# A change to a kernel

A Trainium2 kernel in Tile for eight cores. Each change is traced through the code before it is run; then its result is given, and at the end why.

## The inputs

From the reference program:

~~~python
D_MODEL = 1024
BATCH = 1
SEQ = 512
DEPTH = 2
CHUNK = 64
N_MIXERS = 2
EPS = 1e-6
A_HEADS = 16
A_HEAD_DIM = 64
A_KV_HEADS = 2
A_GROUP = A_HEADS // A_KV_HEADS
A_WINDOW = 128
A_WINDOW_CHUNKS = A_WINDOW // CHUNK
ROPE_THETA = 500000.0
ROPE_DIM = A_HEAD_DIM // 4
A_Q_COLS = A_HEADS * A_HEAD_DIM
A_KV_COLS = A_KV_HEADS * A_HEAD_DIM
A_IN_COLS = A_Q_COLS + 2 * A_KV_COLS
R_HEADS = 4
R_QK_DIM = D_MODEL // R_HEADS
R_V_DIM = 2 * D_MODEL // R_HEADS
R_ROT_BASE = 10000.0
R_QK_COLS = R_HEADS * R_QK_DIM
R_V_COLS = R_HEADS * R_V_DIM
R_IN_COLS = 2 * R_QK_COLS + 2 * R_V_COLS
D_FF = 2816
CONV_WIDTH = 3
N_A_LAYERS = (DEPTH + 1) // 2
N_B_LAYERS = DEPTH // 2
kernel_name = "hybrid_swa_sink_retention_convffn"
_drawn_inputs = setup_float32
def setup_float32(seed: int = 0) -> dict:
    key = jax.random.key(0)
    ks = jax.random.split(key, 14)
    f32 = jnp.float32
    def w(k, shape, fan_in):
        return jax.random.normal(k, shape, f32) * (fan_in ** -0.5)
    return {
        "x": jax.random.normal(ks[0], (BATCH, SEQ, D_MODEL), f32),
        "norm1_g": 1.0 + 0.02 * jax.random.normal(ks[1], (DEPTH, D_MODEL), f32),
        "norm2_g": 1.0 + 0.02 * jax.random.normal(ks[2], (DEPTH, D_MODEL), f32),
        "attn_w_qkv": w(ks[3], (N_A_LAYERS, D_MODEL, A_IN_COLS), D_MODEL),
        "attn_w_o": w(ks[4], (N_A_LAYERS, A_Q_COLS, D_MODEL), A_Q_COLS),
        "attn_q_gain": 1.0 + 0.02 * jax.random.normal(ks[5], (N_A_LAYERS, A_HEAD_DIM), f32),
        "attn_k_gain": 1.0 + 0.02 * jax.random.normal(ks[6], (N_A_LAYERS, A_HEAD_DIM), f32),
        "attn_sinks": 0.5 * jax.random.normal(ks[7], (N_A_LAYERS, A_HEADS), f32),
        "ret_w_in": w(ks[8], (N_B_LAYERS, D_MODEL, R_IN_COLS), D_MODEL),
        "ret_w_o": w(ks[9], (N_B_LAYERS, R_V_COLS, D_MODEL), R_V_COLS),
        "ffn_w_up": w(ks[10], (DEPTH, D_MODEL, 2 * D_FF), D_MODEL),
        "ffn_conv_w": w(ks[11], (DEPTH, CONV_WIDTH, 1, 2 * D_FF), CONV_WIDTH),
        "ffn_conv_b": 0.01 * jax.random.normal(ks[12], (DEPTH, 2 * D_FF), f32),
        "ffn_w_down": w(ks[13], (DEPTH, D_FF, D_MODEL), D_FF),
    }
def setup_float32(seed=0):
    import zlib
    import numpy as np
    out = dict(_drawn_inputs(seed))
    spreads = {}
    factors = {'attn_q_gain': 8.0,
     'attn_k_gain': 8.0,
     'attn_sinks': 8.0,
     'ffn_conv_b': 4.667,
     'norm2_g': 2.923}
    for name, (base, spread) in spreads.items():
        noise = np.random.default_rng([zlib.crc32(name.encode()), seed]).standard_normal(out[name].shape)
        drawn = base * np.exp(spread * noise) if base else spread * noise
        out[name] = __import__('jax').numpy.asarray(drawn.astype(out[name].dtype))
    for name, factor in factors.items():
        out[name] = (out[name] * factor).astype(out[name].dtype)
    return out
def setup_inputs():
    return {k: jnp.asarray(v).astype(jnp.bfloat16) for k, v in setup_float32(0).items()}
~~~

## The kernel

This version passes the check below.

~~~python
import math
import numpy as np
import concourse.bass as bass
from concourse import mybir
BF = mybir.dt.bfloat16
F32 = mybir.dt.float32
F16 = mybir.dt.float16
ALU = mybir.AluOpType
AF = mybir.ActivationFunctionType
AX = mybir.AxisListType
P = 128
T = 512
D = 1024
NH = 2
TH = T // NH
KT = D // P
EPS = 1e-6
C = 8
FF = 2816
FS = FF // C
MP = [128, 128, 96]
SL = [8, 8, 6]
ALL = ("core_a", "core_b", "hbm")
def input_shard_spec():
    return {
        "attn_w_o": (None, None, ALL),
        "ret_w_o": (None, None, ALL),
        "ffn_w_down": (None, None, ALL),
    }
def _host_tables():
    import ml_dtypes
    f = np.float32
    bf = ml_dtypes.bfloat16
    pos = np.arange(T, dtype=f)
    inv = np.power(f(500000.0), -np.arange(8, dtype=f) * f(2.0) / f(16.0)).astype(f)
    ang = pos[:, None] * inv[None, :]
    ca, sa = np.cos(ang).astype(f), np.sin(ang).astype(f)
    arot = np.concatenate([ca, ca, -sa, sa], axis=1)
    arot = arot.reshape(4, P, 32).transpose(1, 0, 2).reshape(P, 128)
    inv = np.power(f(10000.0), -np.arange(128, dtype=f) * f(2.0) / f(256.0)).astype(f)
    ang = inv[:, None] * pos[None, :]
    rc, rs = np.cos(ang), np.sin(ang)
    ident = np.eye(P, dtype=f)
    pairs = np.zeros((P, 4), f)
    for r in range(C):
        pairs[r, r // 2] = 1
    cb = np.concatenate([ident, np.ones((P, P), f), pairs], axis=1).astype(bf)
    rr = np.concatenate([rc, rs], axis=1).astype(bf)
    lg = np.log1p(-np.power(f(2.0), f(-5.0) - np.arange(4, dtype=f))).astype(f)
    s = np.arange(P)[:, None]
    t = np.arange(T)[None, :]
    ok = (s // 64) <= (t // 64)
    dec = np.where(ok[None], np.exp(lg[:, None, None] * np.abs(t - s)[None].astype(f)), 0.0) / 16.0
    cb = np.concatenate([np.ascontiguousarray(cb).view(f), arot.astype(f)], axis=1)
    return cb, rr, dec.astype(f)
def kernel(tc, ins, outs):
    nc = tc.nc
    out = outs[0]
    x = ins["x"]
    cb_np, rr_np, dec_np = _host_tables()
    cb_d = nc.inline_tensor(cb_np, name="cb_tab")
    rr_d = nc.inline_tensor(rr_np, name="rr_tab")
    dec_d = nc.inline_tensor(dec_np, name="dec_tab")
    sp, ac = nc.sync, nc.scalar
    V, A, PE, G = nc.vector, nc.scalar, nc.tensor, nc.gpsimd
    pid_s = sp.partition_id()
    pid_a = ac.partition_id()
    from contextlib import ExitStack
    es = ExitStack()
    with es:
        ET = mybir.EngineType
        es.enter_context(tc.manual_schedule(engines={ET.PE, ET.DVE, ET.Activation, ET.Pool}))
        cp = es.enter_context(tc.sbuf_pool(name="cp", bufs=1))
        wk = es.enter_context(tc.sbuf_pool(name="wk", bufs=2))
        early_cm = tc.sbuf_pool(name="early", bufs=1)
        ea = early_cm.__enter__()
        pm = es.enter_context(tc.psum_pool(name="pm", bufs=5))
        pst = es.enter_context(tc.psum_pool(name="pst", bufs=2))
        pw = es.enter_context(tc.psum_pool(name="pw", bufs=1))
        def ct(name, shape, dt=BF, tag=None):
            return cp.tile(shape, dt, name=name, tag=tag or name)
        def et(name, shape, dt=BF, bufs=2):
            return ea.tile(shape, dt, name=name, tag=name, bufs=bufs)
        def mm(o, l, r, st, sp_):
            PE.matmul(o, l, r, start=st, stop=sp_)
        wz = ct("wz", [P, 512])
        V.memset(wz[:], 0.0)
        wps = pw.tile([P, 512], F32, name="warm")
        def warm(n, w=512):
            ps = wps
            for _ in range(n):
                mm(ps[:, 0:w], wz[:, 0:P], wz[:, 0:w], True, True)
        xt = [et(f"xt{i}", [P, D], bufs=1) for i in range(4)]
        wq = et("wq", [P, KT, 256], bufs=1)
        wo = ct("wo", [P, KT, P])
        cbf = ct("cb", [P, 258], F32)
        cb = cbf[:, 0:130].bitcast(BF)
        rr = ct("rr", [P, 2, T])
        dec = ct("dec", [P, T], F32)
        xown = ct("xown", [P, 4, P])
        wup = [[ct(f"wup0{ab}", [P, KT, FS]) for ab in range(2)], None]
        wdn = [ct("wdn0", [P, 22, P]), None]
        wri = [ct(f"wri{n}", [P, KT, 256]) for n in range(4)]
        wro = ct("wro", [P, 16, P])
        grow = ct("grow", [10, P])
        grow2 = ct("grow2", [3, P])
        crow = ct("crow", [16, FS])
        gcol = ct("gcol", [P, 2], F32)
        grot = ct("grot", [P, 2, 32], F32)
        arg = ct("arg", [P, 4, 2, 32], F32)
        sk = ct("sk", [P, 2])
        ident = cb[:, 0:128]
        ones = cb[:, 128:256]
        pairs = cb[0:8, 256:260]
        arot = cbf[:, 130:258].rearrange("p (t c) -> p t c", c=32)
        sp.dma_start(out=cbf[:], in_=cb_d[:, :])
        sp.dma_start(out=grow[0:8, :], in_=ins["norm1_g"][0, :].rearrange("(k c) -> k c", c=P))
        for i in range(2):
            sp.dma_start(out=xt[i][:], in_=x[0, i * P:(i + 1) * P, :])
        wqd = ins["attn_w_qkv"]
        kv_a = pid_a // 4
        ac.dma_start(out=wq[:, :, 0:128], in_=wqd[0, :, bass.ds(pid_a * 128, 128)].rearrange("(k p) c -> p k c", p=P))
        ac.dma_start(out=wq[:, :, 128:192], in_=wqd[0, :, bass.ds(kv_a * 64 + 1024, 64)].rearrange("(k p) c -> p k c", p=P))
        sp.dma_start(out=wq[:, :, 192:256], in_=wqd[0, :, bass.ds((pid_s // 4) * 64 + 1152, 64)].rearrange("(k p) c -> p k c", p=P))
        sp.dma_start(out=xt[2][:], in_=x[0, 2 * P:3 * P, :])
        for a, nm_ in enumerate(("attn_q_gain", "attn_k_gain")):
            sp.dma_start(out=grow[8 + a:9 + a, :].rearrange("o (e d) -> o e d", e=2),
                         in_=ins[nm_][0:1, :].unsqueeze(1).broadcast_to([1, 2, 64]))
        sp.dma_start(out=xt[3][:], in_=x[0, 3 * P:4 * P, :])
        sp.dma_start(out=sk[:], in_=ins["attn_sinks"][0:1, bass.ds(pid_s * 2, 2)].broadcast_to([P, 2]))
        for ab in range(2):
            c_ = bass.ds(pid_s * FS + ab * FF, FS)
            sp.dma_start(out=crow[ab * 6:ab * 6 + 6, :], in_=ins["ffn_conv_w"][:, :, 0, c_].rearrange("l t c -> (l t) c"))
            sp.dma_start(out=crow[12 + ab * 2:14 + ab * 2, :], in_=ins["ffn_conv_b"][:, c_])
        sp.dma_start(out=grow2[0:2, :], in_=ins["norm2_g"][0:2, bass.ds(pid_s * 128, 128)])
        sp.dma_start(out=grow2[2:3, :], in_=ins["norm1_g"][1:2, bass.ds(pid_s * 128, 128)])
        sp.dma_start(out=wo[:], in_=ins["attn_w_o"][0].rearrange("(p k) c -> p k c", p=P))
        sp.dma_start(out=xown[:], in_=x[0, :, bass.ds(pid_s * 128, 128)].rearrange("(t p) c -> p t c", p=P))
        def load_up(l):
            for ab in range(2):
                sp.dma_start(out=wup[l][ab][:],
                             in_=ins["ffn_w_up"][l, :, bass.ds(pid_s * FS + ab * FF, FS)].rearrange("(k p) c -> p k c", p=P))
        def load_down(l):
            src = ins["ffn_w_down"][l].rearrange("(r q) c -> r q c", r=C)
            for j in range(3):
                sp.dma_start(out=wdn[l][:, 8 * j:8 * j + SL[j], :],
                             in_=src[:, j * P:j * P + MP[j], :].rearrange("r (p a) c -> r p a c", p=16))
        wrd = ins["ret_w_in"]
        hd_s = pid_s // 2
        def gate(dst, src):
            G.tensor_copy(dst, src)
        def load_ri(n, src=None):
            if src is not None:
                gate(wri[n][0:1, 0, 0:1], src)
            off = [hd_s * 256, hd_s * 256 + 1024, pid_s * 256 + 2048, pid_s * 256 + 4096][n]
            sp.dma_start(out=wri[n][:], in_=wrd[0, :, bass.ds(off, 256)].rearrange("(k p) c -> p k c", p=P))
        def load_rd(src):
            gate(rr[0:1, 0, 0:1], src)
            gate(dec[0:1, 0:1], src)
            sp.dma_start(out=rr[:], in_=rr_d[:, :].rearrange("p (a t) -> p a t", a=2))
            sp.dma_start(out=dec[:], in_=dec_d[bass.ds(hd_s, 1), :, :].rearrange("o p t -> (o p) t"))
        def load_ro(src):
            gate(wro[0:1, 0, 0:1], src)
            sp.dma_start(out=wro[:], in_=ins["ret_w_o"][0].rearrange("(k p) c -> p k c", p=P))
        load_up(0)
        load_ri(1)
        load_ri(0)
        load_down(0)
        warm(11)
        tg = pm.tile([P, 16], BF, name="mm")
        PE.transpose(tg[:, 0:8], grow[0:8, :], ident[0:8, 0:8])
        gc1 = ct("gc1", [P, 8], F32)
        V.tensor_copy(gc1[:], tg[:, 0:8])
        nsk = ct("nsk", [P, 2], F32)
        skf = ct("skf", [P, 2], F32)
        mhalf = ct("mhalf", [P, 3], F32)
        V.memset(mhalf[:], -0.5)
        mexp = ct("mexp", [P, 2, 2], F32)
        V.memset(mexp[:, 0, :], -0.5)
        V.memset(mexp[:, 1, :], -1.0)
        mexp8 = ct("mexp8", [P, 8], F32)
        V.memset(mexp8[:], -0.5)
        epsD = ct("epsD", [P, 2], F32)
        V.memset(epsD[:, 0:1], D * EPS)
        V.memset(epsD[:, 1:2], 512 * EPS)
        dg = [ct("dg0", [P, 3, 3, P]), None]
        wqs = et("wqs", [P, KT, 256], F16, bufs=1)
        id16 = ct("id16", [P, P], F16)
        go = ct("go", [P, NH, KT, TH])
        gx = [ct("gx0", [P, NH, C, TH]), ct("gx1", [P, NH, C, TH]), None]
        gst = [ct(f"gst{i}", [C, NH, TH]) for i in range(4)]
        gh = [ct("gh0", [P, NH, 22, TH], tag="gh"), None]
        late = {}
        groups = [list(range(8))]
        cc = None
        sems = []
        def open_cc(shared, n):
            nonlocal cc
            cm = tc.collective(replica_groups=groups, shared_outs=shared, sems=n)
            cc = cm.__enter__()
            sems[:] = list(cc.sems)
            return cm
        cm1 = open_cc([go[:], gx[0][:], gx[1][:], gst[0][:], gst[1][:], gh[0][:]], 16)
        def send(dst, src, pat, **kw):
            s = sems.pop(0)
            inc = cc.remote_dma_broadcast_einops(dst, src, remote_sem=s, repeat=pat, **kw)
            return s, inc, dst
        def recv(tok):
            s, inc, dst = tok
            cc.wait_inc(s, inc, acquire=[dst])
        xT = et("xT", [P, KT, T], bufs=1)
        qkT = et("qkT", [P, 2, T], F16, bufs=1)
        Vo = et("Vo", [P, 4, 64], bufs=1)
        Ve = et("Ve", [P, 5, 64], bufs=1)
        V.memset(Ve[:, 0, :], 0.0)
        x1 = ct("x1", [P, T], F32, tag="x1")
        x2 = ct("x2", [P, T], F32)
        x3b = ct("x3b", [P, T])
        u = [ct("u0", [P, 6, T + 2], tag="u"), None]
        V.memset(u[0][:, :, 0:2], 0.0)
        kr = ct("kr", [P, 2, T])
        vr = ct("vr", [P, 4, 256])
        g32 = ct("g32", [P, 3], F32)
        cw = ct("cw", [P, 3, 16], F32)
        ss = et("ss", [P, 4], F32, 1)
        rsv = et("rsv", [P, 4], F32, 1)
        sqs = [et(f"sq{i}", [P, 3, 65], F32, 1) for i in range(4)]
        r3s = [et(f"r3{i}", [P, 3], F32, 1) for i in range(4)]
        qbs = [et("qb", [P, 2, 4, 64], F16) for _ in range(2)]
        pqs, trs = {}, {}
        def x_sq(tt):
            junk = et("junk", [P, D], BF, 1)
            A.activation(junk[:], xt[tt][:], AF.Square, accum_out=ss[:, tt:tt + 1])
        def x_tr(tt):
            tr = pm.tile([P, KT, P], BF, name="mm")
            for k in range(KT):
                PE.transpose(tr[:, k, :], xt[tt][:, k * P:(k + 1) * P], ident)
            trs[tt] = tr
        def x_ev(tt, eng):
            (A.copy if eng is A else V.tensor_copy)(xT[:, :, tt * P:(tt + 1) * P], trs[tt][:])
        def x_st(tt):
            G.tensor_scalar(sqs[tt][:, :, 64:65], ss[:, tt:tt + 1].unsqueeze(1).broadcast_to([P, 3, 1]), 64 * EPS / D, 64 * EPS * EPS, ALU.mult, ALU.add)
        def x_rs(tt):
            G.tensor_scalar(rsv[:, tt:tt + 1], ss[:, tt:tt + 1], 1.0 / D, EPS, ALU.mult, ALU.add)
            G.tensor_tensor(rsv[:, tt:tt + 1], rsv[:, tt:tt + 1], mhalf[:, 0:1], ALU.pow)
        def at_qkv(tt):
            pq = pm.tile([P, 256], F32, name="mm")
            for k in range(KT):
                mm(pq[:], xT[:, k, tt * P:(tt + 1) * P], wqs[:, k, :], k == 0, k == KT - 1)
            pqs[tt] = pq
        def n_sq(tt):
            A.activation(sqs[tt][:, :, 0:64], pqs[tt][:, 0:192].rearrange("p (a d) -> p a d", d=64), AF.Square)
        def n_v(tt):
            A.mul(Vo[:, tt, :], pqs[tt][:, 192:256], rsv[:, tt:tt + 1])
        def n_ve(tt):
            G.tensor_copy(Ve[0:64, tt, :], Vo[0:64, tt, :])
            G.tensor_copy(Ve[64:128, tt + 1, :], Vo[64:128, tt, :])
        def n_red(tt):
            V.tensor_reduce(r3s[tt][:], sqs[tt][:], AX.X, ALU.add)
            G.tensor_tensor(r3s[tt][:], r3s[tt][:], mhalf[:], ALU.pow)
        rts = {}
        def n_qb(tt):
            h, i = tt // 2, tt % 2
            pq, qb, r3 = pqs[tt], qbs[h], r3s[tt]
            V.tensor_tensor(qb[:, i, 0:2, :], pq[:, 0:128].rearrange("p (a d) -> p a d", d=64),
                            r3[:, 0:2].unsqueeze(2).broadcast_to([P, 2, 64]), ALU.mult)
            V.tensor_scalar(qb[:, i, 2:4, :], pq[:, 128:192].unsqueeze(1).broadcast_to([P, 2, 64]), r3[:, 2:3], None, ALU.mult)
        def n_t(tt):
            h, i = tt // 2, tt % 2
            qb = qbs[h]
            t1 = et("t1", [P, 4, 16], F32)
            t2 = et("t2", [P, 4, 16], F32)
            q4 = qb[:, i, :, :].rearrange("p (a e) d -> p a e d", e=2)
            ar = lambda c, n: arg[:, tt, :, c:c + n].unsqueeze(2).broadcast_to([P, 2, 2, n])
            v4 = lambda t, c, n: t[:, :, c:c + n].rearrange("p (a e) d -> p a e d", e=2)
            V.tensor_tensor(v4(t1, 0, 16), q4[:, :, :, 0:16], ar(0, 16), ALU.mult)
            V.tensor_tensor(v4(t2, 0, 8), q4[:, :, :, 8:16], ar(16, 8), ALU.mult)
            V.tensor_tensor(v4(t2, 8, 8), q4[:, :, :, 0:8], ar(24, 8), ALU.mult)
            rts[tt] = (t1, t2)
        def n_add(tt):
            t1, t2 = rts[tt]
            V.tensor_tensor(qbs[tt // 2][:, tt % 2, :, 0:16], t1[:], t2[:], ALU.add)
        def s_tr(h):
            qb = qbs[h]
            trs2 = [pm.tile([P, 2, P], F16, name="mm") for _ in range(2)]
            for i in range(2):
                for a in range(2):
                    PE.transpose(trs2[a][:, i, :], qb[:, i, 2 * a:2 * a + 2, :].rearrange("p a d -> p (a d)"), id16[:])
            sl = slice(h * TH, (h + 1) * TH)
            V.tensor_scalar(qkT[:, 1, sl], trs2[1][:].rearrange("p i t -> p (i t)"), gcol[:, 1:2], None, ALU.mult)
            A.activation(qkT[:, 0, sl], trs2[0][:].rearrange("p i t -> p (i t)"), AF.Copy, scale=gcol[:, 0:1])
        sst = [dict(mx=et("mx", [P, 2, 2], F32), nm=et("nm", [P, 2, 2], F32), sm=et("sm", [P, 2, 2], F32),
                    ex=et("ex", [P, 2, 2], F32), p=et("p", [P, 2, 2, P], BF), sc=[]) for _ in range(2)]
        def s_mm(h):
            for hd in range(2):
                s_ = pm.tile([P, 2, P], F32, name="mm")
                sst[h]["sc"].append(s_)
                q0, k0 = qkT[hd * 64:hd * 64 + 64, 0, :], qkT[hd * 64:hd * 64 + 64, 1, :]
                if h == 0:
                    V.memset(s_[0:64, 0, 64:128], -1e30)
                for i in range(2):
                    t0 = (2 * h + i) * P
                    mm(s_[64:128, i, :], q0[:, t0 + 64:t0 + 128], k0[:, t0:t0 + 128], True, True)
                    mm(s_[0:64, i, 0:64], q0[:, t0:t0 + 64], k0[:, t0:t0 + 64], True, True)
                    if t0:
                        mm(s_[0:64, i, 64:128], q0[:, t0:t0 + 64], k0[:, t0 - 64:t0], True, True)
        def s_max(h):
            t = sst[h]
            for hd in range(2):
                V.tensor_reduce(t["mx"][:, hd, :], t["sc"][hd][:], AX.X, ALU.max)
                V.tensor_scalar(t["nm"][:, hd, :], t["mx"][:, hd, :], -8.0, nsk[:, hd:hd + 1], ALU.mult, ALU.min)
        def s_exp(h, hd):
            t = sst[h]
            for i in range(2):
                A.activation(t["p"][:, hd, i, :], t["sc"][hd][:, i, :], AF.Exp, bias=t["nm"][:, hd, i:i + 1], scale=8.0,
                             accum_out=t["sm"][:, hd, i:i + 1])
            A.activation(t["ex"][:, hd, :], t["nm"][:, hd, :], AF.Exp, bias=skf[:, hd:hd + 1])
        def s_nrm(h):
            t = sst[h]
            V.tensor_tensor(t["sm"][:], t["sm"][:], t["ex"][:], ALU.add)
            t["ri"] = et("ri", [P, 2, 2], BF)
            with nc.allow_low_precision("softmax weights are bf16"):
                V.reciprocal(t["ri"][:], t["sm"][:])
        def s_spr(h):
            t = sst[h]
            R = pst.tile([P, 2, P], F32, name="st")
            for hd in range(2):
                for i in range(2):
                    mm(R[hd * 64:hd * 64 + 64, i, :], t["ri"][:, hd, i:i + 1].broadcast_to([P, 64]), ident, True, True)
            t["R"] = et("R", [P, 2, P], F32)
            A.copy(t["R"][:], R[:])
        def o_tr(h, hd):
            p_ = sst[h]["p"]
            if hd == 0:
                sst[h]["pT"] = et("pT", [P, 2, 2, P], BF)
            tr = pm.tile([P, 2, P], BF, name="mm")
            for i in range(2):
                PE.transpose(tr[:, i, :], p_[:, hd, i, :], ident)
            V.tensor_copy(sst[h]["pT"][:, hd, :, :], tr[:])
        def o_pv(h):
            pT = sst[h]["pT"]
            po = pm.tile([P, 2, P], F32, name="mm")
            for hd in range(2):
                o = po[hd * 64:hd * 64 + 64, :, :]
                for i in range(2):
                    tt = 2 * h + i
                    mm(o[:, i, 64:128], Vo[:, tt, :], pT[:, hd, i, 64:128], True, True)
                    mm(o[:, i, 0:64], Ve[:, tt, :], pT[:, hd, i, 0:64], True, True)
            sst[h]["po"] = po
        def o_send(h):
            oT = wk.tile([P, TH], BF, name="oT")
            V.tensor_tensor(oT[:], sst[h]["po"][:].rearrange("p i t -> p (i t)"), sst[h]["R"][:].rearrange("p i t -> p (i t)"), ALU.mult)
            return send(go[:, h, :, :], oT[:], "R (p a) f -> S (R p) a f", sizes={"p": 16})
        xg_t = {}
        def out_mm(h, tok):
            recv(tok)
            ps = pm.tile([P, TH], F32, name="mm")
            for i in range(2):
                tt = 2 * h + i
                mm(ps[:, i * P:(i + 1) * P], xown[:, tt, :], ident, i == 0, False)
            for k in range(KT):
                mm(ps[:], wo[:, k, :], go[:, h, k, :], False, k == KT - 1)
            return ps
        def xu_pay(h, ps, xprev, xn, gi):
            sl = slice(h * TH, (h + 1) * TH)
            pay = wk.tile([P, TH], BF, name="pay")
            sq = wk.tile([P, TH], BF, name="sqx")
            if xprev is None:
                V.tensor_scalar(pay[:], ps[:], g32[:, gi:gi + 1], None, ALU.mult)
                A.activation(sq[:], ps[:], AF.Square)
                V.tensor_copy(xn[:, sl], ps[:])
            else:
                V.scalar_tensor_tensor(pay[:], ps[:], g32[:, gi:gi + 1], xg_t[h][:], ALU.mult, ALU.add)
                V.tensor_tensor(xn[:, sl], ps[:], xprev[:, sl], ALU.add)
                A.activation(sq[:], xn[:, sl], AF.Square)
            return send(gx[gi][:, h, :, :], pay[:], "R p f -> S p R f"), sq
        def xu_st(h, xn, sq, sti, gnext=None):
            sl = slice(h * TH, (h + 1) * TH)
            st = pst.tile([P, TH], F32, name="st")
            mm(st[0:1, :], ones[:, 0:1], sq[:], True, True)
            pay2 = wk.tile([1, TH], BF, name="pay2")
            A.copy(pay2[:], st[0:1, :])
            tok = send(gst[sti][:, h, :], pay2[:], "R p f -> S (R p) f")
            if gnext is not None:
                xg_t[h] = wk.tile([P, TH], F32, name="xg")
                A.mul(xg_t[h][:], xn[:, sl], g32[:, gnext:gnext + 1])
            return tok, pay2
        def rs_a(h, tok, sti, sq=False):
            if tok is not None:
                recv(tok)
            st = pst.tile([P, 2], F32, name="st")
            for i in range(2):
                mm(st[:, i:i + 1], gst[sti][:, h, i * P:(i + 1) * P], ones[0:8, 0:1], True, True)
            n = 2 if sq else 1
            xe = wk.tile([P, 2], F32, name="xe")
            A.activation(xe[:], st[:], AF.Identity, bias=epsD[:, 0:1])
            rb = wk.tile([P, n, 2], BF, name=f"rb{n}")
            G.tensor_tensor(rb[:], xe[:].unsqueeze(1).broadcast_to([P, n, 2]), mexp[:, 0:n, :], ALU.pow)
            return rb
        def rs_b(rb, n):
            bc = pst.tile([P, n, TH], F32, name="st")
            for a in range(n):
                for i in range(2):
                    mm(bc[:, a, i * P:(i + 1) * P], rb[:, a, i:i + 1].broadcast_to([P, P]), ident, True, True)
            r = wk.tile([P, n, TH], F32, name=f"rstd{n}")
            A.copy(r[:], bc[:])
            return r
        class Up:
            def __init__(self, l, h, gi, fast=(), nota=()):
                self.l, self.h, self.gi, self.fast, self.nota = l, h, gi, fast, nota
                self.b, self.cb, self.ta, self.ga, self.toks = {}, {}, {}, {}, []
                self.o = 2 + h * TH
                self.up = lambda j: u[l][0:MP[j], 2 * j:2 * j + 2, :]
                self.c = lambda j, ab, tap: ccol(l, j, ab, tap)
            def mm(self, j, ab):
                if j in self.fast:
                    self.b[j, ab] = pm.tile([P, TH], F32, name="mm")
                    dst = self.b[j, ab][0:MP[j], :]
                else:
                    if ab == 0:
                        self.b[j] = pm.tile([P, 2, TH], F32, name="mm")
                    dst = self.b[j][0:MP[j], ab, :]
                for k in range(KT):
                    mm(dst, wup[self.l][ab][:, k, j * P:j * P + MP[j]], gx[self.gi][:, self.h, k, :], k == 0, k == KT - 1)
            def ev1(self, j, ab):
                o, mp = self.o, MP[j]
                V.tensor_tensor(self.up(j)[:, ab, o:o + TH], self.b[j, ab][0:mp, :], self.r[0:mp, 0, :], ALU.mult)
            def ev(self, j):
                o, mp = self.o, MP[j]
                V.tensor_tensor(self.up(j)[:, :, o:o + TH], self.b[j][0:mp, :, :], self.r[0:mp, 0, :].unsqueeze(1).broadcast_to([mp, 2, TH]), ALU.mult)
                if j in self.nota:
                    return
                self.ta[j] = wk.tile([P, TH], F32, name="cva")
                A.mul(self.ta[j][0:mp, :], self.up(j)[:, 0, o:o + TH], self.c(j, 0, 2))
            def conv(self, j, ab, dgt):
                mp, o = MP[j], self.o
                ps = pm.tile([P, TH], F32, name="mm")
                for tap in range(3):
                    mm(ps[0:mp, :], dgt[0:mp, tap, 0:mp], self.up(j)[:, ab, o - 2 + tap:o - 2 + tap + TH], tap == 0, tap == 2)
                return ps
            def cbm(self, j):
                self.cb[j] = self.conv(j, 1, dg[self.l][:, j, :, :])
            def cam(self, j, dgt):
                self.ta[j] = self.conv(j, 0, dgt)
            def gelu(self, j):
                mp = MP[j]
                self.ga[j] = wk.tile([P, TH], BF, name="ga")
                A.activation(self.ga[j][0:mp, :], self.ta[j][0:mp, :], AF.Gelu, bias=self.c(j, 0, 3))
            def tap(self, j, eng=None):
                eng = eng or V
                mp, o = MP[j], self.o
                ta = self.ta[j]
                eng.scalar_tensor_tensor(ta[0:mp, :], self.up(j)[:, 0, o - 1:o - 1 + TH], self.c(j, 0, 1), ta[0:mp, :], ALU.mult, ALU.add)
                eng.scalar_tensor_tensor(ta[0:mp, :], self.up(j)[:, 0, o - 2:o - 2 + TH], self.c(j, 0, 0), ta[0:mp, :], ALU.mult, ALU.add)
                self.gelu(j)
            def prod(self, j):
                mp = MP[j]
                hb = wk.tile([P, TH], BF, name=f"hb{j}")
                V.scalar_tensor_tensor(hb[0:mp, :], self.cb[j][0:mp, :], self.c(j, 1, 3), self.ga[j][0:mp, :], ALU.add, ALU.mult)
                self.toks.append(send(gh[self.l][:, self.h, 8 * j:8 * j + SL[j], :], hb[0:mp, :], "R (p a) f -> S (R p) a f", sizes={"p": 16}))
        def ccol(l, j, ab, tap):
            c_ = 12 + ab * 2 + l if tap == 3 else ab * 6 + l * 3 + tap
            return cw[0:MP[j], j, c_:c_ + 1]
        def make_diag(l, js):
            for j in js:
                for tap in range(3):
                    V.tensor_scalar(dg[l][0:MP[j], j, tap, :], ident[0:MP[j], :], ccol(l, j, 1, tap), None, ALU.mult)
        def ffn_up(l, toks, gi, sti, hooks, fast=()):
            hk = lambda n: hooks.get(n, lambda: None)()
            ua, ub = Up(l, 0, gi), Up(l, 1, gi, fast, (1,) if fast else ())
            recv(toks[0][0])
            ua.mm(0, 0)
            rb = rs_a(0, toks[0][1], sti)
            ua.mm(0, 1)
            ua.mm(1, 0)
            ua.r = rs_b(rb, 1)
            ua.ev(0)
            ua.mm(1, 1)
            hk("rst")
            ua.tap(0)
            hk("banks")
            ua.ev(1)
            ua.mm(2, 0)
            hk("scale")
            hk("pay")
            ua.cbm(0)
            ua.prod(0)
            ua.mm(2, 1)
            hk("st")
            ua.tap(1)
            ua.ev(2)
            ua.cbm(1)
            ua.prod(1)
            recv(toks[1][0])
            ub.mm(0, 0)
            rb = rs_a(1, toks[1][1], sti)
            ua.cbm(2)
            ua.tap(2)
            ub.mm(0, 1)
            ua.prod(2)
            ub.r = rs_b(rb, 1)
            ub.ev(0)
            ub.mm(1, 0)
            ub.mm(1, 1)
            ub.tap(0)
            ub.ev(1)
            ub.mm(2, 0)
            ub.cbm(0)
            ub.prod(0)
            return ua, ub
        def down_mm(l, h, ps, j, tok):
            recv(tok)
            for k in range(8 * j, 8 * j + SL[j]):
                mm(ps[:], wdn[l][:, k, :], gh[l][:, h, k, :], k == 0, k == 21)
        class Ret:
            def __init__(self, h):
                self.h = h
                self.sl = slice(h * TH, (h + 1) * TH)
                self.b = {}
            def proj(self, n, ms=(0, 1)):
                h = self.h
                if 0 in ms:
                    self.b[n] = pm.tile([P, 2, TH], F32, name="mm")
                for m in ms:
                    for k in range(KT):
                        if n == 2:
                            mm(self.b[n][:, m, :], gx[1][:, h, k, m * P:(m + 1) * P], wri[2][:, k, :], k == 0, k == KT - 1)
                        else:
                            mm(self.b[n][:, m, :], wri[n][:, k, m * P:(m + 1) * P], gx[1][:, h, k, :], k == 0, k == KT - 1)
            def rot(self, n):
                sl = self.sl
                raw = lt("rawqk", [P, 2, TH], BF)
                V.tensor_tensor(raw[:], self.b[n][:], self.r[:, n, :].unsqueeze(1).broadcast_to([P, 2, TH]), ALU.mult)
                co, si = rr[:, 0, sl], rr[:, 1, sl]
                if n == 0:
                    self.qr = lt("qr", [P, 2, TH], BF)
                dst = [self.qr[:, 0, :], self.qr[:, 1, :]] if n == 0 else [kr[:, 0, sl], kr[:, 1, sl]]
                ta = lt("rta", [P, 2, TH], BF)
                tb = lt("rtb", [P, 2, TH], BF)
                V.tensor_tensor(ta[:], raw[:], co.unsqueeze(1).broadcast_to([P, 2, TH]), ALU.mult)
                V.tensor_tensor(tb[:], raw[:], si.unsqueeze(1).broadcast_to([P, 2, TH]), ALU.mult)
                V.tensor_tensor(dst[0], ta[:, 0, :], tb[:, 1, :], ALU.subtract)
                V.tensor_tensor(dst[1], ta[:, 1, :], tb[:, 0, :], ALU.add)
            def vev(self):
                A.copy(vr[:, 2 * self.h:2 * self.h + 2, :], self.b[2][:])
            def gev(self):
                self.gs = lt("gs", [P, 2, TH], F32)
                self.th = lt("th", [P, 2, TH], F32)
                V.tensor_tensor(self.gs[:], self.b[3][:], self.r[:, 0, :].unsqueeze(1).broadcast_to([P, 2, TH]), ALU.mult)
                A.activation(self.th[:], self.gs[:], AF.Tanh, scale=0.5)
            def gate(self):
                V.scalar_tensor_tensor(self.gs[:], self.th[:], 1.0, self.gs[:], ALU.add, ALU.mult)
            def score(self):
                h = self.h
                self.nj = 2 * (h + 1)
                self.sds = []
                for j0 in range(0, self.nj, 2):
                    ps = pm.tile([P, 2, TH], F32, name="mm")
                    los = [max(0, j * P - h * TH) for j in (j0, j0 + 1)]
                    for e in range(2):
                        j, n = j0 + e, TH - los[e]
                        for m in range(2):
                            mm(ps[:, e, 0:n], kr[:, m, j * P:(j + 1) * P], self.qr[:, m, los[e]:TH], m == 0, m == 1)
                    for e in range(2):
                        j, lo, n = j0 + e, los[e], TH - los[e]
                        d0 = h * TH + lo - j * P
                        sd = lt(f"sd{j}", [P, TH], BF)
                        V.tensor_tensor(sd[:, 0:n], ps[:, e, 0:n], dec[:, d0:d0 + n], ALU.mult)
                        self.sds.append((sd, lo, n))
            def pv(self):
                h = self.h
                pay = lt("payr", [P, 2, TH], BF)
                self.sq = lt("sqo", [P, 2, TH], BF)
                bank = pm.tile([P, 2, TH], F32, name="mm")
                for m in range(2):
                    for j in range(self.nj):
                        sd, lo, n = self.sds[j]
                        mm(bank[:, m, lo:TH], vr[:, j, m * P:(m + 1) * P], sd[:, 0:n], j == 0, j == self.nj - 1)
                V.scalar_tensor_tensor(pay[:], self.gs[:], 0.5 * math.sqrt(512.0), bank[:], ALU.mult, ALU.mult)
                A.activation(self.sq[:], bank[:], AF.Square)
                self.tg = send(late["gr"][:, h, :, :, :], pay[:], "R p m f -> S p R m f")
            def stat(self, keep=None):
                st = pst.tile([P, TH], F32, name="st")
                for m in range(2):
                    mm(st[0:1, :], ones[:, 0:1], self.sq[:, m, :], m == 0, m == 1)
                pay2 = wk.tile([1, TH], BF, name="pay2")
                A.copy(pay2[:], st[0:1, :])
                if keep is not None:
                    keep.append(pay2)
                self.ts = send(gst[2][:, self.h, :], pay2[:], "R p f -> S (R p) f")
            def out_st(self):
                h = self.h
                recv(self.ts)
                st = pst.tile([P, 2, 4], F32, name="st")
                for i in range(2):
                    mm(st[:, i, :], gst[2][:, h, i * P:(i + 1) * P], pairs, True, True)
                xe = wk.tile([P, 8], F32, name="xe8")
                A.activation(xe[:], st[:].rearrange("p i a -> p (i a)"), AF.Identity, bias=epsD[:, 1:2])
                self.rt = wk.tile([P, 8], F32, name="rt8")
                G.tensor_tensor(self.rt[:], xe[:], mexp8[:], ALU.pow)
            def out_b(self, i):
                h = self.h
                if i == 0:
                    recv(self.tg)
                    self.banks = []
                bank = pm.tile([P, 4, P], F32, name="mm")
                self.banks.append(bank)
                for a in range(4):
                    for k in range(4):
                        kk = 4 * a + k
                        mm(bank[:, a, :], late["gr"][:, h, kk // 2, kk % 2, i * P:(i + 1) * P], wro[:, kk, :], k == 0, k == 3)
            def out_s(self):
                self.rs = []
                for i in range(2):
                    sc = lt(f"rsc{i}", [P, 4, P], BF)
                    V.tensor_tensor(sc[:], self.banks[i][:], self.rt[:, 4 * i:4 * i + 4].unsqueeze(2).broadcast_to([P, 4, P]), ALU.mult)
                    self.rs.append(sc)
            def out_a(self):
                ps = pm.tile([P, TH], F32, name="mm")
                for i in range(2):
                    for a in range(4):
                        mm(ps[:, i * P:(i + 1) * P], self.rs[i][:, a, :], ident, a == 0, a == 3)
                return ps
        def fin_mm(h, pss, j, toks):
            recv(toks[j])
            for i in range(2):
                for k in range(8 * j, 8 * j + SL[j]):
                    mm(pss[i][:], gh[1][:, h, k, i * P:(i + 1) * P], wdn[1][:, k, :], False, k == 21)
        def fin_res(h):
            pss = [pm.tile([P, P], F32, name="mm") for _ in range(2)]
            for i in range(2):
                tt = 2 * h + i
                mm(pss[i][:], x3b[:, tt * P:(tt + 1) * P], ident, True, False)
            return pss
        def fin_out(h, pss):
            for i in range(2):
                tt = 2 * h + i
                fo = wk.tile([P, P], BF, name=f"fo{h}")
                V.tensor_copy(fo[:], pss[i][:])
                tok = send(late["gf"][:, tt, :, :], fo[:], "R p f -> S p R f")
                recv(tok)
                sp.dma_start(out=out[0, tt * P:(tt + 1) * P, :], in_=late["gf"][:, tt, :, :].rearrange("p r f -> p (r f)"))
        H2 = range(NH)
        V.tensor_copy(id16[:], ident)
        x_sq(0)
        x_tr(0)
        x_ev(0, V)
        x_sq(1)
        x_tr(1)
        x_ev(1, V)
        x_st(0)
        x_rs(0)
        x_st(1)
        x_rs(1)
        for k in range(KT):
            if k < 6:
                V.tensor_scalar(wqs[:, k, :], wq[:, k, :], gc1[:, k:k + 1], None, ALU.mult)
            else:
                A.mul(wqs[:, k, :], wq[:, k, :], gc1[:, k:k + 1])
        x_tr(2)
        x_sq(2)
        x_ev(2, V)
        x_st(2)
        at_qkv(0)
        gt_ = pst.tile([P, 2, 16], F32, name="st")
        for a_ in range(2):
            mm(gt_[:, a_, :], ident[0:10, 8 + a_:9 + a_].broadcast_to([10, P]), grow[:, 0:16], True, True)
        for c_, d_, n_ in ((0, 0, 16), (16, 8, 8), (24, 0, 8)):
            V.tensor_copy(grot[:, :, c_:c_ + n_], gt_[:, :, d_:d_ + n_])
        G.tensor_tensor(arg[:], arot.unsqueeze(2).broadcast_to([P, 4, 2, 32]), grot[:].unsqueeze(1).broadcast_to([P, 4, 2, 32]), ALU.mult)
        at_qkv(1)
        n_sq(0)
        n_red(0)
        x_tr(3)
        n_sq(1)
        n_red(1)
        x_sq(3)
        x_ev(3, V)
        tg = pst.tile([P, 16], BF, name="st")
        PE.transpose(tg[:, 0:10], grow[0:10, :], ident[0:10, 0:10])
        x_st(3)
        at_qkv(2)
        at_qkv(3)
        n_qb(0)
        n_v(0)
        V.tensor_copy(gcol[:], tg[:, 8:10])
        n_t(0)
        V.memset(gcol[0:16, :], 1.0)
        V.memset(gcol[64:80, :], 1.0)
        n_sq(2)
        n_qb(1)
        n_v(1)
        n_add(0)
        n_t(1)
        n_red(2)
        n_add(1)
        n_sq(3)
        s_tr(0)
        n_red(3)
        s_mm(0)
        G.tensor_scalar(nsk[:], sk[:], -1.0, None, ALU.mult)
        G.tensor_copy(skf[:], sk[:])
        x_rs(2)
        x_rs(3)
        n_ve(0)
        n_ve(1)
        n_qb(2)
        n_t(2)
        s_max(0)
        s_exp(0, 0)
        s_exp(0, 1)
        n_add(2)
        n_v(2)
        n_qb(3)
        n_t(3)
        n_v(3)
        n_ve(2)
        n_ve(3)
        o_tr(0, 0)
        n_add(3)
        s_nrm(0)
        o_tr(0, 1)
        s_tr(1)
        s_spr(0)
        o_pv(0)
        s_mm(1)
        a = [None, None]
        a[0] = o_send(0)
        s_max(1)
        s_exp(1, 0)
        s_exp(1, 1)
        tg = pst.tile([P, 4], BF, name="st")
        PE.transpose(tg[:, 0:3], grow2[:], ident[0:3, 0:3])
        tg2 = pst.tile([P, 3, 16], BF, name="st")
        for j in range(3):
            PE.transpose(tg2[0:MP[j], j, :], crow[:, j * P:j * P + MP[j]], ident[0:16, 0:16])
        V.tensor_scalar(g32[:, 0:1], tg[:, 0:1], 32.0, None, ALU.mult)
        V.tensor_scalar(g32[:, 1:2], tg[:, 2:3], 32.0, None, ALU.mult)
        V.tensor_scalar(g32[:, 2:3], tg[:, 1:2], 32.0, None, ALU.mult)
        V.tensor_copy(cw[:, 0:2, :], tg2[:, 0:2, :])
        V.tensor_copy(cw[0:96, 2, :], tg2[0:96, 2, :])
        warm(8, 256)
        o_tr(1, 0)
        warm(2, 256)
        o_tr(1, 1)
        s_nrm(1)
        warm(2, 256)
        s_spr(1)
        o_pv(1)
        a[1] = o_send(1)
        A.activation(skf[0:1, 0:1], mhalf[0:1, 0:1], AF.Gelu)
        early_cm.__exit__(None, None, None)
        la = es.enter_context(tc.sbuf_pool(name="late", bufs=1))
        def lt(name, shape, dt=BF, bufs=2):
            return la.tile(shape, dt, name=name, tag=name, bufs=bufs)
        wup[1] = [lt(f"wup1{ab}", [P, KT, FS], bufs=1) for ab in range(2)]
        wdn[1] = lt("wdn1", [P, 22, P], bufs=1)
        dg[1] = lt("dg1", [P, 3, 3, P], bufs=1)
        dga = lt("dga", [P, 2, 3, P], bufs=1)
        b = [[None, None], [None, None]]
        ps = out_mm(0, a[0])
        b[0][0], sq = xu_pay(0, ps, None, x1, 0)
        b[0][1], _ = xu_st(0, x1, sq, 0, 1)
        make_diag(0, [0, 1])
        ps = out_mm(1, a[1])
        b[1][0], sq = xu_pay(1, ps, None, x1, 0)
        b[1][1], p2 = xu_st(1, x1, sq, 0, 1)
        make_diag(0, [2])
        make_diag(1, [0, 1, 2])
        load_rd(p2[0:1, 0:1])
        load_ri(2, p2[0:1, 0:1])
        load_ri(3, p2[0:1, 0:1])
        for t_ in wup[1]:
            gate(t_[0:1, 0, 0:1], p2[0:1, 0:1])
        load_up(1)
        ua, ub = ffn_up(0, b, 0, 0, {})
        ub.mm(2, 1)
        ub.tap(1)
        ub.ev(2)
        ub.cbm(1)
        ub.tap(2)
        ub.prod(1)
        psa = pm.tile([P, TH], F32, name="mm")
        down_mm(0, 0, psa, 0, ua.toks[0])
        ub.cbm(2)
        for j in range(1, 3):
            down_mm(0, 0, psa, j, ua.toks[j])
        d = [[None, None], [None, None]]
        d[0][0], sq = xu_pay(0, psa, x1, x2, 1)
        ub.prod(2)
        psb = pm.tile([P, TH], F32, name="mm")
        down_mm(0, 1, psb, 0, ub.toks[0])
        d[0][1], _ = xu_st(0, x2, sq, 1, 2)
        down_mm(0, 1, psb, 1, ub.toks[1])
        e0, e1 = Ret(0), Ret(1)
        recv(d[0][0])
        e0.proj(1)
        rb = rs_a(0, d[0][1], 1, True)
        down_mm(0, 1, psb, 2, ub.toks[2])
        d[1][0], sq = xu_pay(1, psb, x1, x2, 1)
        e0.proj(0, (0,))
        e0.r = rs_b(rb, 2)
        e0.rot(1)
        e0.proj(0, (1,))
        d[1][1], p2 = xu_st(1, x2, sq, 1, 2)
        e0.rot(0)
        load_ro(p2[0:1, 0:1])
        e0.proj(3)
        e0.gev()
        e0.proj(2, (0,))
        recv(d[1][0])
        recv(d[1][1])
        cm1.__exit__(None, None, None)
        late["gr"] = ct("gr", [P, NH, C, 2, TH])
        late["gf"] = ct("gf", [P, 4, C, P], tag="go")
        gx[2] = ct("gx2", [P, NH, C, TH], tag="gx0")
        gh[1] = ct("gh1", [P, NH, 22, TH], tag="gh")
        late["x3"] = ct("x3", [P, T], F32, tag="x1")
        u[1] = ct("u1", [P, 6, T + 2], tag="u")
        G.memset(u[1][:, :, 0:2], 0.0)
        cm2 = open_cc([late["gr"][:], late["gf"][:], gx[2][:], gst[2][:], gst[3][:], gh[1][:]], 18)
        es.callback(lambda: cm2.__exit__(None, None, None))
        e0.score()
        e0.gate()
        e0.proj(2, (1,))
        e0.vev()
        e1.proj(1, (0,))
        e0.pv()
        e1.proj(1, (1,))
        rb = rs_a(1, None, 1, True)
        for j in (1, 2):
            for tap in range(3):
                V.tensor_scalar(dga[0:MP[j], j - 1, tap, :], ident[0:MP[j], :], ccol(1, j, 0, tap), None, ALU.mult)
        e1.proj(0)
        e0.stat(src := [])
        for j in range(3):
            gate(wdn[1][0:1, 8 * j, 0:1], src[0][0:1, 0:1])
        load_down(1)
        e1.r = rs_b(rb, 2)
        e1.rot(1)
        e1.rot(0)
        e1.proj(3)
        e0.out_st()
        e0.out_b(0)
        e0.out_b(1)
        e0.out_s()
        e1.gev()
        e1.proj(2, (0,))
        ps = e0.out_a()
        g = [[None, None], [None, None]]
        g[0][0], sq = xu_pay(0, ps, x2, late["x3"], 2)
        e1.gate()
        e1.score()
        e1.proj(2, (1,))
        e1.vev()
        g[0][1], _ = xu_st(0, late["x3"], sq, 3)
        e1.pv()
        e1.stat()
        A.copy(x3b[:, 0:TH], late["x3"][:, 0:TH])
        def h_banks():
            e1.out_b(0)
            e1.out_b(1)
        def h_pay():
            ps = e1.out_a()
            g[1][0], h_pay.sq = xu_pay(1, ps, x2, late["x3"], 2)
        def h_st():
            g[1][1], _ = xu_st(1, late["x3"], h_pay.sq, 3)
            A.copy(x3b[:, TH:T], late["x3"][:, TH:T])
        ua, ub = ffn_up(1, g, 2, 3, {"rst": e1.out_st, "banks": h_banks, "scale": e1.out_s, "pay": h_pay, "st": h_st}, (2,))
        ub.ev1(2, 0)
        ub.cam(1, dga[:, 0, :, :])
        ub.gelu(1)
        ub.cbm(1)
        ub.mm(2, 1)
        ub.prod(1)
        ub.ev1(2, 1)
        ub.cam(2, dga[:, 1, :, :])
        ub.gelu(2)
        ub.cbm(2)
        ub.prod(2)
        pa = fin_res(0)
        for j in range(3):
            fin_mm(0, pa, j, ua.toks)
        fin_out(0, pa)
        pb = fin_res(1)
        for j in range(3):
            fin_mm(1, pb, j, ub.toks)
        fin_out(1, pb)
~~~

## The check

Each version is built for the chip and then run in the instruction-level simulator with its race detector on. The run must end, and the outputs must be finite and agree with the reference within bounds. A version can fail by a data race, a semaphore race, a deadlock, NaN or inf, wrong values, a read of memory that it has not written, or a refusal by the build. The simulator fills memory that was never written with NaN and refuses most reads of bytes that still belong to an earlier tile. Tile gives a tile its slot at its first write; tiles of one tag take their slots in the order in which the code first writes them, while other ready work may be reordered; a deadlock over slots is found when the kernel is built.

## Change 1, to the kernel above

~~~diff
--- before.py
+++ after.py
@@ -432,6 +432,9 @@
                     return
                 self.ta[j] = wk.tile([P, TH], F32, name="cva")
                 A.mul(self.ta[j][0:mp, :], self.up(j)[:, 0, o:o + TH], self.c(j, 0, 2))
+            def ta1(self, j):
+                self.ta[j] = wk.tile([P, TH], F32, name="cva")
+                A.mul(self.ta[j][0:MP[j], :], self.up(j)[:, 0, self.o:self.o + TH], self.c(j, 0, 2))
             def conv(self, j, ab, dgt):
                 mp, o = MP[j], self.o
                 ps = pm.tile([P, TH], F32, name="mm")
@@ -467,9 +470,10 @@
                     V.tensor_scalar(dg[l][0:MP[j], j, tap, :], ident[0:MP[j], :], ccol(l, j, 1, tap), None, ALU.mult)
         def ffn_up(l, toks, gi, sti, hooks, fast=()):
             hk = lambda n: hooks.get(n, lambda: None)()
-            ua, ub = Up(l, 0, gi), Up(l, 1, gi, fast, (1,) if fast else ())
+            ua, ub = Up(l, 0, gi), Up(l, 1, gi, fast)
             recv(toks[0][0])
             ua.mm(0, 0)
+            hk("first")
             rb = rs_a(0, toks[0][1], sti)
             ua.mm(0, 1)
             ua.mm(1, 0)
@@ -621,9 +625,10 @@
                     for a in range(4):
                         mm(ps[:, i * P:(i + 1) * P], self.rs[i][:, a, :], ident, a == 0, a == 3)
                 return ps
-        def fin_mm(h, pss, j, toks):
-            recv(toks[j])
-            for i in range(2):
+        def fin_mm(h, pss, j, toks, iis=(0, 1)):
+            if iis[0] == 0:
+                recv(toks[j])
+            for i in iis:
                 for k in range(8 * j, 8 * j + SL[j]):
                     mm(pss[i][:], gh[1][:, h, k, i * P:(i + 1) * P], wdn[1][:, k, :], False, k == 21)
         def fin_res(h):
@@ -632,8 +637,8 @@
                 tt = 2 * h + i
                 mm(pss[i][:], x3b[:, tt * P:(tt + 1) * P], ident, True, False)
             return pss
-        def fin_out(h, pss):
-            for i in range(2):
+        def fin_out(h, pss, iis=(0, 1)):
+            for i in iis:
                 tt = 2 * h + i
                 fo = wk.tile([P, P], BF, name=f"fo{h}")
                 V.tensor_copy(fo[:], pss[i][:])
@@ -756,7 +761,6 @@
         wup[1] = [lt(f"wup1{ab}", [P, KT, FS], bufs=1) for ab in range(2)]
         wdn[1] = lt("wdn1", [P, 22, P], bufs=1)
         dg[1] = lt("dg1", [P, 3, 3, P], bufs=1)
-        dga = lt("dga", [P, 2, 3, P], bufs=1)
         b = [[None, None], [None, None]]
         ps = out_mm(0, a[0])
         b[0][0], sq = xu_pay(0, ps, None, x1, 0)
@@ -828,9 +832,6 @@
         e0.pv()
         e1.proj(1, (1,))
         rb = rs_a(1, None, 1, True)
-        for j in (1, 2):
-            for tap in range(3):
-                V.tensor_scalar(dga[0:MP[j], j - 1, tap, :], ident[0:MP[j], :], ccol(1, j, 0, tap), None, ALU.mult)
         e1.proj(0)
         e0.stat(src := [])
         for j in range(3):
@@ -855,7 +856,6 @@
         e1.vev()
         g[0][1], _ = xu_st(0, late["x3"], sq, 3)
         e1.pv()
-        e1.stat()
         A.copy(x3b[:, 0:TH], late["x3"][:, 0:TH])
         def h_banks():
             e1.out_b(0)
@@ -866,22 +866,24 @@
         def h_st():
             g[1][1], _ = xu_st(1, late["x3"], h_pay.sq, 3)
             A.copy(x3b[:, TH:T], late["x3"][:, TH:T])
-        ua, ub = ffn_up(1, g, 2, 3, {"rst": e1.out_st, "banks": h_banks, "scale": e1.out_s, "pay": h_pay, "st": h_st}, (2,))
+        ua, ub = ffn_up(1, g, 2, 3, {"first": e1.stat, "rst": e1.out_st, "banks": h_banks, "scale": e1.out_s, "pay": h_pay, "st": h_st}, (2,))
+        ub.tap(1)
         ub.ev1(2, 0)
-        ub.cam(1, dga[:, 0, :, :])
-        ub.gelu(1)
+        ub.ta1(2)
         ub.cbm(1)
+        pa = fin_res(0)
+        fin_mm(0, pa, 0, ua.toks)
         ub.mm(2, 1)
         ub.prod(1)
+        ub.tap(2)
         ub.ev1(2, 1)
-        ub.cam(2, dga[:, 1, :, :])
-        ub.gelu(2)
+        fin_mm(0, pa, 1, ua.toks)
+        fin_mm(0, pa, 2, ua.toks, (0,))
+        fin_out(0, pa, (0,))
         ub.cbm(2)
         ub.prod(2)
-        pa = fin_res(0)
-        for j in range(3):
-            fin_mm(0, pa, j, ua.toks)
-        fin_out(0, pa)
+        fin_mm(0, pa, 2, ua.toks, (1,))
+        fin_out(0, pa, (1,))
         pb = fin_res(1)
         for j in range(3):
             fin_mm(1, pb, j, ub.toks)
~~~

### Trace

1. Hunks in order.
- `Up.ta1` added: ACT writes a `cva` tile (wk, 2 slots) from `u[l]`.
- `ffn_up`: `ub` loses its `nota`, so `ub.ev(1)` now allocates a `cva`. A new hook `first` sits after `ua.mm(0, 0)`.
- `fin_mm` gains `iis`, and `recv` runs only when `iis[0] == 0`.
- `fin_out` gains `iis`.
- The `dga` tile and the loop that fills it go.
- `e1.stat()` moves from after `e1.pv()` to the hook `first`.
- Tail: `cam` on `dga` becomes `tap(1)`, `ta1(2)`, `tap(2)`. `fin_res(0)`, the `fin_mm(0, ...)` calls and `fin_out(0, ...)` are interleaved with the end of `ub`.

2. Names. Is anything removed still used? `dga` appeared in the `lt` line, the fill loop and two `cam` calls, and all four are deleted. `cam` and `nota` remain as unused code with a default. In layer 0, `fast=()` already gave an empty `nota`, so `Up(l, 1, gi, fast)` is the same object there. `ua` is unchanged in both layers.

3. `cva` slots (2) in layer 1. First writes: ua0 at `ua.ev(0)`, ua1 at `ua.ev(1)`, ua2 at `ua.ev(2)`, ub0 at `ub.ev(0)`, ub1 at `ub.ev(1)`, ub2 at `ub.ta1(2)`. Last reads are the gelus inside the taps.
- ua2 takes ua0's slot; `ua.tap(0)` is earlier in the code.
- ub0 takes ua1's; `ua.tap(1)` stands before `ua.ev(2)`.
- ub1 takes ua2's; `ua.tap(2)` stands before `ub.mm(0, 1)`.
- ub2 takes ub0's; `ub.tap(0)` stands before `ub.ev(1)`.

Every release precedes its allocation on in-order engines, so no ACT instruction waits for a later one.

4. `ga` slots (2). Layer 1 creates ua0, ua1, ua2, ub0, ub1, ub2. ub1 comes at `ub.tap(1)` and takes ua2's slot, read by `ua.prod(2)` earlier. ub2 comes at `ub.tap(2)` and takes ub0's, read by `ub.prod(0)` at the end of `ffn_up`. Both close.

5. Data for the taps. `ub.tap(1)` reads `ub.ta[1]`, written by `A.mul(self.ta[j]...)` in `ub.ev(1)`, which no longer returns early. It reads columns `o - 1` and `o - 2` with o = 258, so 257 to 512 and 256 to 511; columns 256 and 257 come from `ua.ev(1)`. For j = 2, `ub.ev1(2, 0)` writes `up(2)[:, 0, 258:514]`, `ta1(2)` scales it by tap 2, and `tap(2)` adds taps 1 and 0. Does `tap(2)` need the ab = 1 half, which `ev1(2, 1)` writes only afterwards? It indexes `[:, 0, ...]` alone, so no. `cbm(2)` uses ab = 1 and stands after `ev1(2, 1)`. The three-tap sum and bias match what `cam` plus `gelu` gave, now with fp32 weights from `cw`.

6. Operand rules. In the taps, `ta` and `up` are SBUF, both starting at partition 0, so the Trainium skill's warning on different start quadrants (VectorE) does not apply. `ta1` is ACT on SBUF with a `[96,1]` scale. Both are legal.

7. DVE and ACT order across the tail. DVE: tap(1) pair, ev1(2,0), prod(1), tap(2) pair, ev1(2,1), fo copy, prod(2), fo copy. ACT: gelu(1), ta1(2) mul, gelu(2). prod(1) needs gelu(1), which needs the tap(1) pair. The tap(2) pair needs the ta1 mul, which needs ev1(2,0). gelu(2) needs the tap(2) pair, and prod(2) needs gelu(2). Each edge points backward, so there is no cycle.

8. `pm` slots (5). Number the late tiles: ub.b[1]=0, b[2,0]=1, cb0=2, cb1=3, pa0=4, pa1=5, b[2,1]=6, cb2=7, pb0=8, pb1=9. Does holding pa0 and pa1 this early starve PE?
- At pa1, tiles 1 to 5 may be live; tile 0 is freed by `ub.ev(1)`, earlier.
- Tile 6 needs one free: tile 1 is released by `ev1(2, 0)`, tile 2 by `prod(0)`, both before it in the code and not dependent on tile 6.
- Tile 7 takes the other.
- Tile 8 gets tile 3's, released by `prod(1)`, or tile 6's.
- Tile 9 gets one of those or pa0's, copied by `fin_out(0, pa, (0,))`.

At most five are live when each is written, so the suspicion of a slot deadlock does not hold.

9. PSUM accumulation groups. pa0 opens with `mm(..., ident, True, False)` and stays open while cb1-type groups, b[2,1] and pa1 run. The skill's PSUM page says a `first_mm` clears bits over a whole bank in the quadrants written, so a shared bank would lose partial sums. Each `pm.tile` is padded to one bank, so pa0 and pa1 lie in different banks from each other and from the rest. pa0 gets k 0–7, 8–15, 16–21 and stops at 21; pa1 gets the same, the last six in the separate `(1,)` call. No k is dropped or doubled. The `fo` copy reads pa0 while PE writes cb2 or pa1: different banks, hence no collision.

10. The skipped `recv`. `fin_mm(0, pa, 2, ua.toks, (1,))` reads `gh[1][:, 0, 16:22, 128:256]`. The call with `(0,)` earlier ran `recv(toks[2])`, whose `acquire=[dst]` covers `gh[1][:, 0, 16:22, :]`, so both i. Its PE reads are later in program order. The other j calls use the default `(0, 1)` and do wait. This closes. The `ub.prod` sends between write `gh[1][:, 1, ...]`, a disjoint half.

11. Moved `e1.stat`. It reads `self.sq` made in `e1.pv()`; tag `sqo` has two slots and no third user. `out_st`, which does `recv(self.ts)`, runs at hook `rst`, after `first`, so `ts` exists. Its pst tile is taken after that of `xu_st(0, ...)` and before that of `rs_a`, the same sequence as before; each is drained by an ACT copy or activation that precedes the next need.

12. Cross-core waits. `recv(toks[0][0])` now comes before `e1.stat`'s send. It waits for `g[0][0]`, sent by every core in `xu_pay` earlier, with no dependence on `e1.ts`. Likewise `recv(tok)` in `fin_out(0, pa, (0,))` now precedes the send of `ub.prod(2)`. The other cores' gf sends for this `recv` depend on `ua.toks[2]`, sent in `ffn_up`, never on `ub.prod(2)`. Whichever queue holds the wait, no ring of cores forms.

13. Semaphore count in the second collective: e0 tg and ts (2), g[0] (2), e1 tg and ts (2), g[1] (2), ua (3), ub (3), gf (4): 18, matching `open_cc(..., 18)`. Pops move, but each token carries its own semaphore and all cores run the same code.

14. Remaining reads. `fin_res(0)` uses `x3b[:, 0:TH]`, copied before `ffn_up`; the second half is written in `h_st`, before `fin_res(1)`. `wdn[1]` is loaded by `load_down(1)` well before. `late["gf"]` slices per `tt` are separate, and `fo0` has two slots for two tiles. SBUF shrinks by `dga`.

15. Weighing. No fault was met. The riskiest new access is the unguarded `gh[1]` read in the `(1,)` call, closed by `recv(toks[j])` in the preceding `(0,)` call; next is the early hold of pa0 and pa1, closed by `ev1(2, 0)` and `prod(0)` freeing banks. The forecast is that the version passes.

Verdict before the run: it passes the check (chance of passing: 88 in 100).

### Result

The version passed the check.

## Why change 1 passed

A near version deadlocked:

~~~text
concourse.bass_interp.DeadlockException: Deadlock detected!
 Core 1 deadlocked waiting for Sem97 (barrier_Pool_Activation_PE_DVE_SP_release), sem=0 is_ge 1 in instruction I-2959
 Core 1 deadlocked waiting for Sem111 (collective_10_88), sem=32 is_ge 48 in instruction I-3122
~~~

From that version to this one:

~~~diff
--- before.py
+++ after.py
@@ -627,5 +627,6 @@
                 return ps
         def fin_mm(h, pss, j, toks, iis=(0, 1)):
-            recv(toks[j])
+            if iis[0] == 0:
+                recv(toks[j])
             for i in iis:
                 for k in range(8 * j, 8 * j + SL[j]):
~~~

The place most likely to break is the split of `fin_mm(0, pa, 2, ...)` into an `(0,)` call and a `(1,)` call. Between them they read `gh[1][:, 0, 16:22, :]`, one half of the columns each, and one send of `ua.prod(2)` fills it. The rule that decides comes from how the tools treat the call and not from a skill page: `cc.wait_inc`, as called here, executes nothing, but declares that the slot will gain `inc`. Later accesses of the acquired buffer wait for that total, and the end of the kernel waits for every announced count.

`if iis[0] == 0:` keeps one declaration per send. The `(1,)` reads remain ordered, because `acquire=[dst]` of the `(0,)` call covers all columns of the slice.

The near version differs only in an unconditional `recv(toks[j])`, so token 2 was declared twice while its data was sent once. Its message, `sem=32 is_ge 48` on `collective_10_88`, is short by exactly 16, one broadcast's increments. The other 16 already in the count likely come from an earlier use of the same semaphore; the print does not show it. The message names no token, but the second declaration of token 2 is all that the differing lines add. The barrier wait in I-2959 is likely a consequence.

On a chip. No chip run of this version is shown, and a pass in the simulator leaves that open.

The trace in hindsight. The forecast was right. Step 10 decided it by tracing the `(1,)` reads to the `(0,)` call's acquire. It asked only whether omitting the second `recv` was safe; that repeating it would over-announce the count goes unsaid, and step 13 counts sends, correctly 18, but not declarations.

Step 9 is false in "stays open while cb1-type groups": `cbm(1)` precedes `fin_res(0)` and `cbm(2)` follows pa0's stop, so pa0 spans only b[2,1] and pa1's matmuls.

Step 12 is false in "It waits for `g[0][0]`": `recv` executes nothing; later accesses of its acquired buffer wait. Step 10 has the same slip in "do wait": the calls only declare the count, and the matmuls that read `gh[1]` wait for it.

The result settles for the checker the slot order of step 8 and the moved `e1.stat`.

To carry over. When a change splits a function that calls `cc.wait_inc` into several calls, check that each send is still declared exactly once, and that this declaration precedes every read of the acquired bytes.
